# A change to a kernel

A Trainium2 kernel in raw Bass. Each change is traced through the code before it is run; then its result is given, and at the end why.

## The inputs

From the reference program:

~~~python
D_MODEL = 1024
BATCH = 1
SEQ = 512
DEPTH = 2
CTX_LEN = 256
GRID_W = 64
HEAD_DIM = 64
N_HEADS_A = 8
N_KV_A = 2
N_HEADS_B = 8
N_KV_B = 2
WINDOW = 128
BLOCK = 128
D_FF = -(-8 * D_MODEL // (3 * 256)) * 256
ROPE_THETA = 10000.0
NORM_EPS = 1e-6
NEG_INF = -1e30
Q_A = N_HEADS_A * HEAD_DIM
KV_A = N_KV_A * HEAD_DIM
Q_B = N_HEADS_B * HEAD_DIM
KV_B = N_KV_B * HEAD_DIM
IN_SIZES = (Q_A, KV_A, KV_A, Q_B, KV_B, KV_B, D_MODEL, D_MODEL)
IN_COLS = Q_A + 2 * KV_A + Q_B + 2 * KV_B + 2 * D_MODEL
ROPE_BASE = 10000.0
RW_HEADS = 4
RW_HEAD_DIM = 64
RW_DIM = RW_HEADS * RW_HEAD_DIM
RW_DECAY_RANK = 32
RW_A_RANK = 32
RW_V_RANK = 32
RW_GATE_RANK = 64
RW_GN_EPS = 64e-5
RW_IN = 3 * RW_DIM + RW_DECAY_RANK + RW_A_RANK + RW_GATE_RANK
RET_HEADS = 4
RET_HEAD_DIM = 64
RET_DIM = RET_HEADS * RET_HEAD_DIM
RET_CHUNK = 128
RET_IN = 4 * RET_DIM
MLA_HEADS = 8
MLA_NOPE = 64
MLA_ROPE = 32
MLA_V = 64
MLA_Q_RANK = 384
MLA_KV_RANK = 256
MLA_DIM = MLA_HEADS * MLA_V
ATTN_BLOCK = 128
def setup_inputs(seed=0):
    out = dict(first_inputs(seed))
    for name, value in second_inputs(seed + 1).items():
        if name != "x":
            out[name + "_2"] = value
    return out
def setup_inputs(seed=0):
    import zlib
    import numpy as np
    out = dict(_drawn_inputs(seed))
    spreads = {}
    factors = {'b_ada': 2.802,
     'norm1_g': 8.0,
     'norm2_g': 4.044,
     'q_norm_g': 8.0,
     'k_norm_g': 8.0,
     'sink_a': 8.0,
     'rw_w2_2': 3.706,
     'rw_a0_2': 3.879,
     'rw_k_k_2': 3.875,
     'rw_gn_w_2': 2.873,
     'rw_gn_b_2': 8.0,
     'rw_v0_2': 200.0,
     'mla_q_norm_2': 7.486,
     'mla_kv_norm_2': 4.463,
     'rw_v1_2': 8.0,
     'rw_v2_2': 8.0}
    for name, (base, spread) in spreads.items():
        noise = np.random.default_rng([zlib.crc32(name.encode()), seed]).standard_normal(out[name].shape)
        drawn = base * np.exp(spread * noise) if base else spread * noise
        out[name] = jnp.asarray(drawn.astype(out[name].dtype))
    for name, factor in factors.items():
        out[name] = (out[name] * factor).astype(out[name].dtype)
    return out
~~~

## The kernel

This version passes the check below. Parts that the changes do not touch are left out, as marked.

~~~python
from contextlib import ExitStack
import numpy as np
import concourse.bass as bass
from concourse import mybir
F32 = mybir.dt.float32
F32R = mybir.dt.float32r
I32 = mybir.dt.int32
ALU = mybir.AluOpType
ACT = mybir.ActivationFunctionType
AX_X = mybir.AxisListType.X
P = 128
D = 1024
KD = D // P
S = 512
C = 256
T = S + C
DEPTH = 2
HD = 64
# ... lines 19 to 25 left out
BANK = 512
UNIT = 1024
RING = 4
SPLIT = 2
ADA_COLS = 256
MOD_COLS = 56
Z_KA, Z_VA, Z_KB, Z_VB, Z_QA, Z_QB, Z_GA, Z_GB = 0, 1, 2, 3, 4, 8, 12, 20
# ... lines 33 to 37 left out
CHUNK = 64
# ... lines 39 to 59 left out
    at = 0
    for row, m in parts:
# ... lines 62 to 89 left out
        keys, queries = pair_order(2), order[pair_order(8)]
# ... lines 91 to 94 left out
        out.append(np.stack([gate, up], axis=1).reshape(-1, P, UNIT))
# ... lines 96 to 106 left out
        for part in range(2):
# ... lines 108 to 111 left out
        out.append(np.stack([gate, up], axis=1).reshape(-1, P, UNIT))
# ... lines 113 to 119 left out
    parts = {"final1": columns(a["final_norm_g"]), "final2": columns(a["final_norm_2"])}
# ... lines 121 to 145 left out
    same = (i[:, None] // HD) == (i[None, :] // HD)
    before = i[:, None] < i[None, :]
# ... lines 148 to 155 left out
    before, after = np.where(i[None, :] >= i[:, None], 0.0, NEG), np.where(i[None, :] <= i[:, None], 0.0, NEG)
# ... lines 157 to 166 left out
    row, to = (i % CHUNK)[:, None], np.arange(CHUNK)[None, :]
# ... lines 168 to 186 left out
    at, where, rows = 0, {}, []
# ... lines 188 to 194 left out
        self.sem, self.base = sem, 0
    def at(self, n):
        return self.base + n
class Chain:
    def __init__(self, sem):
        self.sem, self.base, self.step, self.loop = sem, 0, 0, None
    def link(self, engine, ins):
        self.step += 1
        ins.then_inc(self.sem, 1)
        value = self.base + self.step
        engine.wait_ge(self.sem, value if self.loop is None else self.loop + value)
    def enter(self, i, per):
        self.base, self.step = self.base + self.step, 0
        self.loop, self.per = i * per, per
    def leave(self, times):
        assert self.step == self.per, (self.step, self.per)
        self.base, self.step, self.loop = self.base + times * self.per, 0, None
class Gemm:
    def __init__(self, tiles, body, units, parts, segs):
        self.tiles, self.body, self.units, self.parts, self.segs = tiles, body, units, parts, segs
        self.turns = (tiles - 2) // body if (tiles - 2) // body >= 2 else 0
def build(nc, dram, where, where1, where2, where3, n_units):
    with ExitStack() as ctx:
        counts = []
        def count(name):
            counts.append(Count(ctx.enter_context(nc.semaphore(name))))
            return counts[-1]
# ... lines 222 to 224 left out
        def at(name, shape, offset=None, dt=F32):
            if offset is None:
                offset = place["end"]
                place["end"] += -(-4 * int(np.prod(shape[1:])) // 32) * 32
            return nc.alloc_sbuf_tensor_at(name, shape, dt, offset=offset, align_bytes=32), offset
        ring, _ = at("ring", [P, RING, UNIT])
        xL, _ = at("xL", [P, KD, S])
        xC, _ = at("xC", [P, KD, C])
        hL, h_at = at("hL", [P, KD, S])
        hC, _ = at("hC", [P, KD, C])
        low, _ = at("low", [P, KD * T], h_at, F32R)
        high, high_at = at("high", [P, KD * T], None, F32R)
        arena, arena_at = at("arena", [P, Z_TILES * T])
        arena_r, _ = at("arena_r", [P, Z_TILES * T], arena_at, F32R)
        small, _ = at("small", [P, sum(n for _, n in where.values())])
        const, _ = at("const", [P, sum(n for _, n in where1.values())])
        mod, _ = at("mod", [P, MOD_COLS, 2])
        gain, _ = at("gain", [P, 2, KD, 2])
        eps, _ = at("eps", [P, 2])
        stat, _ = at("stat", [P, 32])
        neg_sink, _ = at("neg_sink", [P, 8])
        keep, _ = at("keep", [P, SHIFTED])
        decay_end, _ = at("decay_end", [P, 2, S // CHUNK])
        tmp, _ = at("tmp", [P, 2, T])
        work, work_at = at("work", [P, 2, T])
        rstd, _ = at("rstd", [P, 2, T])
        vtok, _ = at("vtok", [P, T // P, 2 * P])
        w_high, _ = at("w_high", [P, SPLIT, UNIT], work_at, F32R)
# ... lines 253 to 258 left out
        high_f, _ = at("high_f", [P, KD * T], high_at)
        low_f, _ = at("low_f", [P, KD * T], h_at)
        inv_rms, _ = at("inv_rms", [P, S], cond_at)
        const3, _ = at("const3", [P, sum(n for _, n in where3.values())], cond_at + 4 * S)
        inverses, _ = at("inverses", [P, 4, 2, 4, CHUNK], scan_at)
        related, _ = at("related", [P, 4, 4, CHUNK], scan_at + 8192)
        end_mix, _ = at("end_mix", [P, 4, 4, 2, CHUNK], scan_at + 12288)
        states, _ = at("states", [P, S // CHUNK, 2, CHUNK], scan_at + 20480)
        early, _ = at("early", [P, 4, 4, CHUNK], h_at)
        reads, _ = at("reads", [P, 4, 4, CHUNK], h_at + 4096)
        start_mix, _ = at("start_mix", [P, 4, 4, 2, CHUNK], h_at + 8192)
        ps = ctx.enter_context(nc.psum_tensor("ps", [P, 8 * BANK], F32))
# ... lines 271 to 290 left out
        chain_v, chain_s, chain_g = chain("chain_v"), chain("chain_s"), chain("chain_g")
# ... lines 292 to 298 left out
        def con(name):
            at, n = where1[name]
            return const[:, at:at + n]
        def bank(n, w=BANK):
# ... lines 303 to 325 left out
        def split_unit(act, dve, v, c, i, turns, w_high=w_high, w_low=w_low, SPLIT=SPLIT):
            slot, place = (stream["split"] + c) % SPLIT, (stream["used"] + c) % RING
            if act:
                wait_unit(act, stream["used"] + c, turns, i)
                if i is not None or stream["split"] + c >= SPLIT:
                    act.wait_ge(split_used.sem, v + (stream["split"] + 1 - SPLIT))
                act.activation(w_high[:, slot, :], ring[:, place, :], ACT.Copy).then_inc(unit_high.sem, 1)
            if dve:
                dve.wait_ge(unit_high.sem, v + (stream["split"] + 1))
                dve.tensor_tensor(w_low[:, slot, :], ring[:, place, :], w_high[:, slot, :].bitcast(F32),
                                  ALU.subtract).then_inc(unit_free.sem, 1)
# ... lines 337 to 343 left out
        def gemm_tensor(pe, g, inner=(), late=None):
# ... lines 345 to 365 left out
            def beside(t):
# ... lines 367 to 431 left out
        def split_hidden(where_to):
            first = KF * T
            out = []
            if where_to == "both":
                after = 6
                for k in range(KF):
                    if k < after:
                        hi = arena_r[:, first + k * T:first + (k + 1) * T]
                    else:
                        half, n = divmod(k - after, 8)
                        hi = (high, low)[half][:, n * T:(n + 1) * T]
# ... lines 443 to 457 left out
        class Modulation:
# ... lines 459 to 504 left out
            def finish_columns(self, dve, groups, sets):
                c0, n = 2 * self.block0, 2 * self.blocks
                for s in range(2):
                    for h in range(2):
                        got = groups[:, 32 * h:32 * h + n].rearrange("p (b s) -> p b s", s=2)[:, :, s]
                        out = mod[:, c0:c0 + n, s].rearrange("p (b h) -> p b h", h=2)[:, :, h]
                        bias = col(f"b_ada{self.l}", c0, n).rearrange("p (b h) -> p b h", h=2)[:, :, h]
# ... lines 512 to 552 left out
        class Rows:
# ... lines 554 to 582 left out
            def vector_parts(self, dve, t):
                for m in self.by_tile.get(t, ()):
                    n, s = self.steps[m]
                    _, to, both = self.jobs[n]
# ... lines 587 to 622 left out
        with nc.Block() as block:
            @block.sync
            def _(sync):
                sync.dma_start(small[:, :], dram["small"]).then_inc(params_in.sem, 16)
                sync.dma_start(const[:, :], dram["const1"]).then_inc(params_in.sem, 16)
                sync.dma_start(cond[:, :, :], dram["cond"]).then_inc(params_in.sem, 16)
                sync.dma_start(xL[:, :, :], dram["x"]).then_inc(tokens_in.sem, 16)
                sync.dma_start(xC[:, :, :], dram["ctx"]).then_inc(tokens_in.sem, 16)
                first_mod.sync(sync)
                load_units(sync, RING)
                sync.wait_ge(params_in.sem, 48)
            @block.tensor
            def _(pe):
                pe.wait_ge(left_s.sem, 1)
                for t in range(first_mod.hooks):
                    if t == 1:
                        pe.wait_ge(squares_sum.sem, KD - 1)
                        for b, at, w in ((5, 0, S), (6, S, C)):
                            mm = pe.matmul(bank(b, w), con("mean_all"), tmp[:, 1, at:at + w], start=True, stop=True)
                        mm.then_inc(pe_ready.sem, 1)
                    first_mod.tensor_parts(pe, t)
# ... lines 644 to 665 left out
            def _(act):
# ... lines 667 to 674 left out
                act.activation(tmp[:, 0, :], ps[:, 5 * BANK:5 * BANK + T], ACT.Abs_reciprocal_sqrt,
                               bias=eps[:, 0:1]).then_inc(act_ready.sem, 1)
# ... lines 677 to 680 left out
        left_v.base, left_s.base, params_in.base = 2, 1, 48
        squares_in.base, squares_sum.base, pe_ready.base, act_ready.base = KD, KD - 1, 1, 1
        def stream_segs(both):
            return [(0, S, xL)] + ([(S, C, xC)] if both else [])
        def last_norm(gain_of):
            with nc.Block() as block:
                @block.tensor
                def _(pe):
                    mean_of_squares(pe, [(0, 0, S)])
                @block.scalar
                def _(act):
                    act.wait_ge(pe_ready.sem, pe_ready.at(1))
                    act.activation(rstd[:, 0, 0:S], bank(0), ACT.Abs_reciprocal_sqrt, bias=eps[:, 0:1]).then_inc(act_ready.sem, 1)
                @block.vector
                def _(dve):
                    dve.wait_ge(act_ready.sem, act_ready.at(1))
                    inverse_root(dve, rstd[:, 0, 0:S], bank(0), EPS, rstd[:, 1, 0:S])
                    for k in range(KD):
                        dve.scalar_tensor_tensor(xL[:, k, :], xL[:, k, :], gain_of(k), rstd[:, 0, 0:S], ALU.mult,
                                                 ALU.mult).then_inc(vec_ready.sem, 1)
                @block.sync
                def _(sync):
                    for k in range(0, KD, 2):
                        sync.wait_ge(vec_ready.sem, vec_ready.at(k + 2))
                        sync.dma_start(dram["out"][:, k:k + 2, :], xL[:, k:k + 2, :]).then_inc(out_sent.sem, 16)
                    sync.wait_ge(out_sent.sem, 16 * KD // 2)
        class Norm:
# ... lines 708 to 723 left out
            def scalar(self, act, gemms, first):
                act.wait_ge(pe_ready.sem, pe_ready.at(1))
                act.activation(tmp[:, 0, 0:self.total], self.mean, ACT.Abs_reciprocal_sqrt,
                               bias=eps[:, 0:1]).then_inc(act_ready.sem, 1)
# ... lines 728 to 806 left out
        class LateNorm:
# ... lines 808 to 812 left out
            def high(self, act, k, own):
                act.activation(self.halves(k)[0], xL[:, k, :], ACT.Copy, scale=self.gain_of(k)).then_inc(high_ready.sem, 1)
            def low(self, dve, k, own):
                hi, lo = self.halves(k)
                dve.wait_ge(high_ready.sem, high_ready.at(own + k + 1))
                dve.scalar_tensor_tensor(lo, xL[:, k, :], self.gain_of(k), hi.bitcast(F32), ALU.mult,
                                         ALU.subtract).then_inc(low_ready.sem, 1)
            def squares(self, act, t):
# ... lines 821 to 823 left out
                for n, scale in enumerate((1.0, self.twice(t))):
# ... lines 825 to 828 left out
                    act.activation(dst, xL[:, t, :], ACT.Square, scale=scale).then_inc(squares_in.sem, 1)
# ... lines 830 to 839 left out
            def tensor(self, pe):
# ... lines 841 to 845 left out
                pe.matmul(bank(7), con("mean_all"), inv_rms[:, :], start=True, stop=True).then_inc(pe_ready.sem, 1)
            def scalar(self, act):
                if self.twice:
                    act.wait_ge(vec_ready.sem, vec_ready.at(1))
                    act.activation(inv_rms[:, :], bank(7), ACT.Abs_reciprocal_sqrt).then_inc(act_ready.sem, 1)
                    act.activation(first_root[:, :], bank(6), ACT.Abs_reciprocal_sqrt, bias=eps[:, 0:1]).then_inc(act_ready.sem, 1)
                else:
                    act.wait_ge(pe_ready.sem, pe_ready.at(1))
                    act.activation(inv_rms[:, :], bank(7), ACT.Abs_reciprocal_sqrt, bias=eps[:, 0:1]).then_inc(act_ready.sem, 1)
# ... lines 855 to 1005 left out
                def _(sync):
                    run(sync, "sync", stages, saved)
                @block.tensor
                def _(pe):
                    run(pe, "tensor", stages, saved)
                @block.vector
                def _(dve):
                    run(dve, "vector", stages, saved)
                @block.scalar
                def _(act):
                    run(act, "scalar", stages, saved)
                @block.gpsimd
                def _(pool):
                    run(pool, "gpsimd", stages, saved)
# ... lines 1020 to 1031 left out
        class ToZ(Evict):
# ... lines 1033 to 1036 left out
            def scalar(self, act, g, t, c):
                if g.on_scalar:
                    wait_tile(act, g, t)
                    act.activation(z[:, bass.ds(t + g.z0, 1), S:T].rearrange("p a t -> p (a t)"),
                                   bank(4 * (c % 2) + 1, C), ACT.Copy).then_inc(left_s.sem, 1)
# ... lines 1042 to 1052 left out
        class Heads:
# ... lines 1054 to 1057 left out
            values = {3: (Z_VA, 2), 5: (Z_VB, 2)}
# ... lines 1059 to 1076 left out
                        mm = pe.transpose(ps[:, b * BANK + n * P:b * BANK + n * P + P], z[:, tile, n * P:n * P + P], con("ident"))
# ... lines 1078 to 1091 left out
            def scalar_parts(self, act, t):
                if t - 1 in self.values:
                    tile, b = self.values[t - 1]
                    act.wait_ge(values_turned.sem, values_turned.at(1 + (tile == Z_VB)))
                    act.activation(z[:, tile, :], ps[:, b * BANK:b * BANK + T], ACT.Copy).then_inc(values_out.sem, 1)
# ... lines 1097 to 1103 left out
                if t - 2 in self.normed:
# ... lines 1105 to 1109 left out
                    act.activation(self.root[:, 0:w], ps[:, self.SUM * BANK:self.SUM * BANK + w], ACT.Abs_reciprocal_sqrt,
                                   bias=eps[:, 0:1]).then_inc(root_out.sem, 1)
            def vector_parts(self, dve, t):
# ... lines 1113 to 1131 left out
                if t in self.turned:
                    m, tile = self.of_turn.index(t), self.turned[t]
                    if tile in self.normed.values():
                        dve.wait_ge(normed_out.sem, normed_out.at(list(self.normed.values()).index(tile) + 1))
# ... lines 1136 to 1145 left out
            def gpsimd(self, pool):
                for m, tile in enumerate(self.turned.values()):
                    x = z[:, tile, 0:S]
                    pool.wait_ge(turn_sin.sem, turn_sin.at(m + 1))
                    chain_g.link(pool, pool.tensor_tensor(x, x, con("cos1"), ALU.mult))
                    pool.tensor_tensor(x, x, tmp[:, m % 2, 0:S], ALU.add).then_inc(turn_out.sem, 1)
            def finish(self):
                for c, n in ((values_turned, 2), (values_out, 2), (sq_out, 5), (mean_in, 5), (mean_read, 5), (root_out, 5), (normed_out, 5),
                             (turn_sin, 10), (turn_out, 10)):
                    c.base += n
        scores_in, max_out, exp_out, probs_out = (count(n) for n in ("scores_in", "max_out", "exp_out", "probs_out"))
# ... lines 1157 to 1163 stand in the diff
                return e * 1024 + (i % 2 * BANK if pairs[i]["keys"] <= BANK else 0)
            def clear_of(i):
                if i and (pairs[i]["keys"] > BANK or pairs[i - 1]["keys"] > BANK):
                    return i
                return max(0, i - 1)
            def sinks(i):
                return sum(pair["sink"] is not None for pair in pairs[:i])
            def begun(i):
                def count(i):
                    small = [pair["keys"] <= BANK for pair in pairs[i:i + 2]]
                    return min(n, i + 1 + (small == [True, True]))
# ... lines 1175 to 1177 left out
            with nc.Block() as block:
                @block.sync
                def _(sync):
                    for part in beside:
                        part.sync_parts(sync)
                @block.tensor
                def _(pe):
                    def scores(i):
                        pair = pairs[i]
                        for e in range(2):
                            if clear_of(i):
                                pe.wait_ge(exp_out.sem, exp_out.at(2 * (clear_of(i) - 1) + e + 1))
                            if pair["wide"] or e:
                                for c in range(len(pair["scores"][0])):
                                    for f in ((e,) if pair["wide"] else (0, 1)):
                                        q, k, at, w = pair["scores"][f][c]
                                        to = scores_at(i, f) + at
                                        mm = pe.matmul(ps[:, to:to + w], q, k, start=True, stop=True)
                                if pair["wide"]:
                                    mm.then_inc(scores_in.sem, 1)
                        if not pair["wide"]:
                            mm.then_inc(scores_in.sem, 2)
                    def turn(j):
                        pair = pairs[j]
                        tiles = pair["keys"] // P
                        for e in range(2):
                            pe.wait_ge(probs_out.sem, probs_out.at(2 * j + e + 1))
                            if j:
                                pe.wait_ge(turned_out.sem, turned_out.at(2 * j))
                            for m in range(tiles):
                                to = turned_at(j, e) + m * P
                                mm = pe.transpose(ps[:, to:to + P], probs[:, j % 3, e, m * P:m * P + P], con("ident"))
                            mm.then_inc(turned_in.sem, 1)
                    def values(j):
                        pair = pairs[j]
                        pe.wait_ge(turned_out.sem, turned_out.at(2 * j + 2))
                        if beside:
                            pe.wait_ge(heads_out.sem, heads_out.at(j + 1))
                        elif j:
                            pe.wait_ge(heads_copied.sem, heads_copied.at(j))
                        tiles = pair["keys"] // P
# ... lines 1219 to 1223 left out
                        mm.then_inc(heads_in.sem, 1)
# ... lines 1225 to 1236 left out
                def _(dve):
                    def maxima(i):
                        pair = pairs[i]
                        st, keys = stat[:, 8 * (i % 4):8 * (i % 4) + 8], pair["keys"]
                        for e in range(2):
                            dve.wait_ge(scores_in.sem, scores_in.at(2 * i + e + 1))
# ... lines 1243 to 1248 left out
                            if pair["sink"] is not None:
                                dve.tensor_scalar(st[:, 2 + e:3 + e], st[:, e:e + 1], -scale, pair["sink"][e][1],
                                                  ALU.mult, ALU.min).then_inc(max_out.sem, 1)
                            else:
                                dve.tensor_scalar(st[:, 2 + e:3 + e], st[:, e:e + 1], -scale, None,
                                                  ALU.mult).then_inc(max_out.sem, 1)
                    def normalize(j):
                        pair, st = pairs[j], stat[:, 8 * (j % 4):8 * (j % 4) + 8]
                        dve.wait_ge(exp_out.sem, exp_out.at(2 * j + 2))
                        if pair["sink"] is not None:
                            dve.wait_ge(sinks_out.sem, sinks_out.at(sinks(j + 1)))
                            chain_v.link(dve, dve.tensor_tensor(st[:, 4:6], st[:, 4:6], st[:, 6:8], ALU.add))
                        chain_v.link(dve, dve.reciprocal(st[:, 4:6], st[:, 4:6]))
# ... lines 1262 to 1275 stand in the diff
                        for m in begun(i):
                            maxima(m)
                        for part in beside:
                            part.vector_parts(dve, i)
                @block.scalar
                def _(act):
                    def copy(j, e):
                        keys = pairs[j]["keys"]
                        act.wait_ge(turned_in.sem, turned_in.at(2 * j + 2))
                        act.activation(probs[:, j % 3, e, 0:keys], ps[:, turned_at(j, e):turned_at(j, e) + keys],
                                       ACT.Copy).then_inc(turned_out.sem, 1)
                    def exponent(i, e):
                        pair, st = pairs[i], stat[:, 8 * (i % 4):8 * (i % 4) + 8]
                        keys = pair["keys"]
                        act.wait_ge(max_out.sem, max_out.at(2 * i + e + 1))
                        if i >= 3:
                            act.wait_ge(heads_in.sem, heads_in.at(i - 2))
                        act.activation(probs[:, i % 3, e, 0:keys], ps[:, scores_at(i, e):scores_at(i, e) + keys],
                                       ACT.Exp, bias=st[:, 2 + e:3 + e], scale=scale,
                                       accum_out=st[:, 4 + e:5 + e]).then_inc(exp_out.sem, 1)
                    def sink(i):
                        pair, st = pairs[i], stat[:, 8 * (i % 4):8 * (i % 4) + 8]
                        for e in range(2):
                            ins = act.activation(st[:, 6 + e:7 + e], pair["sink"][e][0], ACT.Exp, bias=st[:, 2 + e:3 + e])
                        ins.then_inc(sinks_out.sem, 1)
                    def heads(j):
                        act.wait_ge(heads_in.sem, heads_in.at(j + 1))
                        return act.activation(pairs[j]["y"], ps[:, O_AT:O_AT + P], ACT.Copy)
                    def clear():
                        return act.activation(ps[:, O_AT:O_AT + P], con("ident"), ACT.Copy, scale=0.0)
                    if beside:
                        clear().then_inc(heads_out.sem, 1)
                    for i in range(n + 2):
                        if i < n:
                            exponent(i, 0)
                            exponent(i, 1)
                            if pairs[i]["sink"] is not None:
                                sink(i)
                        if i == n:
                            split_unit(act, None, 0, 0, None, 0)
# ... lines 1316 to 1324 stand in the diff
                                part.scalar_parts(act, i)
                            if beside:
                                act.wait_ge(heads_copied.sem, heads_copied.at(i - 1))
                                clear().then_inc(heads_out.sem, 1)
                            if i == n:
                                split_unit(act, None, 1, 1, None, 0)
                @block.gpsimd
                def _(pool):
                    def split(y, hi, lo):
                        chain_g.link(pool, pool.tensor_copy(hi, y))
                        pool.tensor_tensor(lo, y, hi.bitcast(F32), ALU.subtract)
                    for parts in more:
                        split(*parts)
                    for j, pair in enumerate(pairs):
                        pool.wait_ge(heads_copied.sem, heads_copied.at(j + 1))
                        split(pair["y"], *pair["halves"])
            for part in beside:
                part.finish()
            heads_copied.base += n
            heads_out.base += bool(beside)
            sinks_out.base += sinks(n)
# ... lines 1346 to 1351 stand in the diff
            ctx_tiles = [S // P, S // P + 1]
            def v_of(branch, e, tiles):
                return [z[:, (Z_VA, Z_VB)[branch], m * P + e * HD:m * P + e * HD + HD] for m in tiles]
            for pair in range(4):
                sink = [(col(f"sink{l}", pair + 4 * e), neg_sink[:, pair + 4 * e:pair + 4 * e + 1]) for e in range(2)]
                for n in range(S // P):
# ... lines 1358 to 1360 left out
                    scores = [[(z[r, Z_QA + pair, n * P:n * P + P], z[r, Z_KA, near[0] * P:near[0] * P + w], 0, w),
                               (z[r, Z_QA + pair, n * P:n * P + P], z[r, Z_KA, S:T], w, C)] +
                              [(z[r, Z_QA + pair, n * P:n * P + P], z[r, Z_KA, m * P:m * P + P], w + C, P) for m in after]
                              for r in halves]
                    keys = w + C + len(after) * P
                    first = 0 if n else P
# ... lines 1367 to 1374 stand in the diff
                for n in range(C // P if l == 0 else 0):
                    for branch, (zq, zk) in enumerate(((Z_QA, Z_KA), (Z_QB, Z_KB))):
                        own.append({"scores": [[(z[r, zq + pair, S + n * P:S + n * P + P], z[r, zk, S:T], 0, C)] for r in halves],
                                    "mask": None, "keys": C, "wide": False, "sink": sink if branch == 0 else None,
                                    "y": hC[:, 4 * branch + pair, n * P:n * P + P],
                                    "halves": (z_r[:, zq + pair, S + n * P:S + n * P + P],
                                               loC[:, 4 * branch + pair, n * P:n * P + P]),
                                    "values": [v_of(branch, e, ctx_tiles) for e in range(2)]})
            return pairs + own
# ... lines 1384 to 1524 left out
        def gemm(tiles, body, units, parts, segs, split, on_scalar=False):
# ... lines 1526 to 1528 left out
        def mlp(both, gate, normed, halves, after, beside=None, later=None, also=()):
# ... lines 1530 to 1589 left out
        def place_at(first, n=1):
            return arena[:, first:first + n * UNIT]
        cond0 = place_at(Z_GB * T + 5 * T - 2 * UNIT, 2)
        rows0 = Rows(row_jobs[:3 * KD],
                     {1: 2, 2: 2, 3: 4, 4: 4, 5: 2, 6: 4, 7: 2, 8: 4, 9: 1, 10: 3, 11: 2, 12: 3, 13: 1, 14: 4, 15: 1, 16: 3, 17: 4, 18: 2},
                     cond0, [place_at(Z_GB * T + 5 * T - 4 * UNIT + n * UNIT) for n in range(2)], ps[:, 6 * BANK:8 * BANK], 1,
                     [(19, 0, 2 * KD, 3 * KD, 2 * KD, 2, 1)], True, 18)
# ... lines 1597 to 1603 stand in the diff
                                          ([(None, z_r[:, Z_QA + k, S:T], loC[:, k, :])] if both else []) for k in range(KD)])
            out = gemm(KD, 4, 1, K8, segments(both), [sums.halves(k, both) for k in range(KD)])
            out.z0 = 0
            merge.z0 = 0
            cond1, cond2 = place_at(0, 2), place_at(KF * T - 2 * UNIT, 2)
            rows1 = Rows(row_jobs[3 * KD:] + later[:4], {t: 3 for t in range(KD)}, cond1,
# ... lines 1610 to 1627 left out
        def flat(m):
            return m.rearrange("p a t -> p (a t)")
# ... lines 1630 to 1633 left out
        W_L, W_LW, W_A, W_G, W_KK, W_KP = (pair_array(n) for n in range(6))
# ... lines 1635 to 1639 left out
        class Prepare(Evict):
# ... lines 1641 to 1647 left out
            def scalar(self, act, g, t, c):
                if t < SHIFTED:
# ... lines 1650 to 1652 left out
                    act.activation(tmp[:, t % 2, 1:S + 1], z2[:, t, :], ACT.Copy,
                                   scale=col(f"mu{self.l}", t)).then_inc(mixed.sem, 1)
# ... lines 1655 to 1704 left out
            def scalar_parts(self, act, t):
# ... lines 1706 to 1721 left out
                elif t == 5:
# ... lines 1723 to 1726 left out
                    if l > 0:
                        act.wait_ge(v_rank.sem, v_rank.at(1))
                        act.activation(self.rank_v, ps[0:RW_V, 1 * BANK:2 * BANK], ACT.Copy).then_inc(v_in.sem, 1)
# ... lines 1730 to 1740 left out
                elif t in (14, 15, 17, 18):
                    n = (14, 15, 17, 18).index(t)
                    dst, scale = ((t0, 1.0), (t1, 1.0), (t0, -1.0), (t1, 1.0))[n]
                    act.wait_ge(expo_in.sem, expo_in.at(n + 1))
                    act.activation(dst, dst if n in (0, 3) else W_L, ACT.Exp, scale=scale).then_inc(expo_out.sem, 1)
            def tables(self, tile):
                return (cos_mla, sin_mla) if tile == Z2_KR else (cos_ret, sin_ret)
            def turn(self, dve, t):
                m, tile = list(self.turned).index(t), self.turned[t]
                dve.wait_ge(left_v.sem, left_v.at(tile + 1))
                if m >= 2:
                    dve.wait_ge(turn_out.sem, turn_out.at(m - 1))
                for q in range(4):
                    here, there = slice(32 * q, 32 * q + 32), slice(32 * (q ^ 1), 32 * (q ^ 1) + 32)
                    ins = dve.tensor_tensor(tmp[there, m % 2, 0:S], z2[here, tile, :], self.tables(tile)[1][here, :], ALU.mult)
                ins.then_inc(turn_sin.sem, 1)
# ... lines 1757 to 1762 left out
            def vector_parts(self, dve, t):
# ... lines 1764 to 1810 left out
                elif t == 13:
                    dve.tensor_tensor(t0, W_L, W_LW, ALU.subtract).then_inc(expo_in.sem, 2)
# ... lines 1813 to 1819 left out
                elif t == 16:
# ... lines 1821 to 1824 left out
                    for n in range(2):
                        by_chunk = W_L[:, n, :].rearrange("p (c t) -> p c t", t=CHUNK)
                        end = by_chunk[:, :, CHUNK - 1:CHUNK].to_broadcast([P, S // CHUNK, CHUNK])
# ... lines 1828 to 1855 left out
        class Latents:
# ... lines 1857 to 1876 left out
            def root(self, act, m):
# ... lines 1878 to 1880 left out
                act.activation(self.places(m)[2], bank(self.BANK_AT), ACT.Abs_reciprocal_sqrt, bias=eps[:, 0:1],
                               scale=D / (P * self.groups[m][1])).then_inc(lat_root.sem, 1)
# ... lines 1883 to 1902 left out
        def rwkv_scan(l):
# ... lines 1904 to 1916 left out
            end = whole(W_KP).rearrange("p (q j t) -> p q j t", j=2, t=CHUNK)
            by_chunk = W_L.rearrange("p j (n c t) -> p c n j t", n=tiles, c=2)
            chunks = 2 * tiles
            PRODUCTS, TOKENS, PARTS, LEVELS, EARLY, READS = (2, 4, 6), 0, 2, 4, 6, 0
            SOLVED, STEPS, CHAIN_AT = (7, 7, 7, 2), (6, 6, 4, 2), 6 * BANK + 384
            def mask(name, times=4):
# ... lines 1923 to 1935 left out
            with nc.Block() as block:
# ... lines 1937 to 2098 left out
                def _(pool):
                    for n in range(tiles):
                        pool.wait_ge(mats_out.sem, mats_out.at(3 * n + 1))
                        every = inverses[:, n].rearrange("p k h t -> p (k h) t")
                        pool.tensor_tensor(every, every, mask("eye", 8), ALU.add).then_inc(eye_out.sem, 1)
# ... lines 2104 to 2234 left out
        def mixers(l):
# ... lines 2236 to 2268 left out
            with nc.Block() as block:
                @block.sync
                def _(sync):
                    load_units(sync, u0 + 5 + RING)
                @block.tensor
                def _(pe):
# ... lines 2275 to 2311 left out
                    def turn(src, b):
                        for n in range(tiles):
                            for j in range(2):
                                at = b * BANK + (2 * n + j) * P
                                mm = pe.transpose(ps[:, at:at + P], src[:, j, n * P:n * P + P], con("ident"))
                        mm.then_inc(ret_tok.sem, 1)
                    def scores(half):
                        for n in (2 * half, 2 * half + 1):
                            for j in range(2):
                                for e in range(2):
                                    at = (SCORES[half] + e) * BANK + (2 * (n % 2) + j) * P
                                    mm = pe.matmul(ps[:, at:at + P], K[halves[e], j, n * P:n * P + P],
                                                   Q[halves[e], j, n * P:n * P + P], start=True, stop=True)
                        mm.then_inc(ret_s.sem, 1)
# ... lines 2326 to 2381 left out
                def _(pool):
                    late = lambda m: m[:, :, P:S].rearrange("p j (n t) -> p j n t", t=P)
                    decay = con2("q_decay").rearrange("p (j t) -> p j t", j=2).unsqueeze(2).to_broadcast([P, 2, tiles - 1, P])
                    def queries_cos(m):
                        wait_up(pool, ROTATE[m])
                        pool.tensor_tensor(rope_x[:, m, :], rope_x[:, m, :], cos_mla, ALU.mult).then_inc(rope_cos.sem, 1)
                    pool.tensor_tensor(late(q_late), late(Q), decay, ALU.mult).then_inc(ret_q.sem, 1)
                    queries_cos(0)
                    queries_cos(1)
                @block.scalar
                def _(act):
# ... lines 2393 to 2395 left out
                    def shared(e):
# ... lines 2397 to 2525 left out
        def second_projection(l, normed, beside=None):
# ... lines 2527 to 2553 left out
    parts = constants2()
# ... lines 2555 to 2580 left out
~~~

## The check

Each version is built for the chip and then run in the instruction-level simulator with its race detector on. The run must end, and the outputs must be finite and agree with the reference within bounds. A version can fail by a data race, a semaphore race, a deadlock, NaN or inf, wrong values, a read of memory that it has not written, or a refusal by the build. The simulator fills memory that was never written with NaN and refuses most reads of bytes that still belong to an earlier tile.

## Change 1, to the kernel above

~~~diff
--- before.py
+++ after.py
@@ -1157,7 +1157,7 @@
         sinks_out, heads_copied = count("sinks_out"), count("heads_copied")
         turned_in, turned_out, heads_in, heads_out = (count(n) for n in ("turned_in", "turned_out", "heads_in", "heads_out"))
         probs = at("probs", [P, 3, 2, T], high_at)[0]
-        def attention(pairs, scale, beside=(), more=(), heads_on_vector=False):
+        def attention(pairs, scale, beside=(), more=()):
             n = len(pairs)
             T_AT, O_AT = 2048, 3584 + 384
             def scores_at(i, e):
@@ -1262,14 +1262,9 @@
                         for e in range(2):
                             p = probs[:, j % 3, e, 0:pair["keys"]]
                             dve.tensor_scalar(p, p, st[:, 4 + e:5 + e], None, ALU.mult).then_inc(probs_out.sem, 1)
-                    def heads(j):
-                        dve.wait_ge(heads_in.sem, heads_in.at(j + 1))
-                        dve.tensor_copy(pairs[j]["y"], ps[:, O_AT:O_AT + P]).then_inc(heads_copied.sem, 1)
                     for i in range(n + 3):
                         if 0 <= i - 1 < n:
                             normalize(i - 1)
-                        if heads_on_vector and i >= 3:
-                            heads(i - 3)
                         if i == n:
                             split_unit(None, dve, 0, 0, None, 0)
                             split_unit(None, dve, 1, 1, None, 0)
@@ -1316,9 +1311,7 @@
                         if 0 <= i - 1 < n:
                             copy(i - 1, 0)
                             copy(i - 1, 1)
-                        if heads_on_vector and i == n + 1:
-                            split_unit(act, None, 1, 1, None, 0)
-                        if i >= 2 and not heads_on_vector:
+                        if i >= 2:
                             ins = heads(i - 2)
                             ins.then_inc(heads_copied.sem, 1)
                             for part in beside:
@@ -1346,6 +1339,166 @@
             for c, m in ((scores_in, 2), (max_out, 2), (exp_out, 2), (probs_out, 2), (turned_in, 2), (turned_out, 2),
                          (heads_in, 1), (heads_out, int(bool(beside)))):
                 c.base += m * n
+        def attention_by_bank(pairs, scale, heads_on_vector=False):
+            n = len(pairs)
+            T_AT, O_AT = 6 * BANK, 7 * BANK
+            chunks = [-(-2 * pair["keys"] // BANK) for pair in pairs]
+            chunk0 = [sum(chunks[:i]) for i in range(n + 1)]
+            def scores_at(i, e):
+                return (i % 2) * 3 * BANK + e * (T if pairs[i]["keys"] > BANK else BANK)
+            def sinks(i):
+                return sum(pair["sink"] is not None for pair in pairs[:i])
+            def flat(i):
+                return probs[:, i % 3].rearrange("p e t -> p (e t)")
+            def of_head(i, e):
+                return flat(i)[:, e * pairs[i]["keys"]:(e + 1) * pairs[i]["keys"]]
+            def chunk(i, c):
+                return c * BANK, min((c + 1) * BANK, 2 * pairs[i]["keys"])
+            with nc.Block() as block:
+                @block.tensor
+                def _(pe):
+                    def scores(i):
+                        pair = pairs[i]
+                        if i >= 2:
+                            pe.wait_ge(exp_out.sem, exp_out.at(2 * (i - 2) + 2))
+                        for c in range(len(pair["scores"][0])):
+                            for f in ((0, 1) if c % 2 == 0 else (1, 0)):
+                                q, k, at, w = pair["scores"][f][c]
+                                to = scores_at(i, f) + at
+                                mm = pe.matmul(ps[:, to:to + w], q, k, start=True, stop=True)
+                        mm.then_inc(scores_in.sem, 2)
+                    def turn(j, c):
+                        first, end = chunk(j, c)
+                        pe.wait_ge(probs_out.sem, probs_out.at(2 * j + (1 if end <= pairs[j]["keys"] else 2)))
+                        if chunk0[j] + c:
+                            pe.wait_ge(turned_out.sem, turned_out.at(chunk0[j] + c))
+                        for at in range(first, end, P):
+                            to = T_AT + at - first
+                            mm = pe.transpose(ps[:, to:to + P], flat(j)[:, at:at + P], con("ident"))
+                        mm.then_inc(turned_in.sem, 1)
+                    def values(j):
+                        pair = pairs[j]
+                        pe.wait_ge(turned_out.sem, turned_out.at(chunk0[j + 1]))
+                        if j:
+                            pe.wait_ge(heads_copied.sem, heads_copied.at(j))
+                        tiles = pair["keys"] // P
+                        for m in range(tiles):
+                            for e in range(2):
+                                mm = pe.matmul(ps[e * HD:e * HD + HD, O_AT:O_AT + P], pair["values"][e][m],
+                                               of_head(j, e)[:, m * P:m * P + P], start=(m == 0), stop=(m == tiles - 1))
+                        mm.then_inc(heads_in.sem, 1)
+                    scores(0)
+                    scores(1)
+                    for i in range(1, n + 2):
+                        j = i - 1
+                        if j < n:
+                            turn(j, 0)
+                        if i + 1 < n:
+                            scores(i + 1)
+                        if j < n and chunks[j] > 1:
+                            turn(j, 1)
+                        if j >= 1:
+                            values(j - 1)
+                        if j < n and chunks[j] > 2:
+                            turn(j, 2)
+                @block.vector
+                def _(dve):
+                    def maxima(i):
+                        pair = pairs[i]
+                        st, keys = stat[:, 8 * (i % 4):8 * (i % 4) + 8], pair["keys"]
+                        dve.wait_ge(scores_in.sem, scores_in.at(2 * i + 2))
+                        for e in range(2):
+                            part = ps[:, scores_at(i, e):scores_at(i, e) + keys]
+                            if pair["mask"] is not None:
+                                chain_v.link(dve, dve.tensor_tensor_reduce(
+                                    part, part, pair["mask"], 1.0, -3e38, ALU.add, ALU.max, st[:, e:e + 1]))
+                            else:
+                                chain_v.link(dve, dve.tensor_reduce(st[:, e:e + 1], part, AX_X, ALU.max))
+                            if pair["sink"] is not None:
+                                dve.tensor_scalar(st[:, 2 + e:3 + e], st[:, e:e + 1], -scale, pair["sink"][e][1],
+                                                  ALU.mult, ALU.min).then_inc(max_out.sem, 1)
+                            else:
+                                dve.tensor_scalar(st[:, 2 + e:3 + e], st[:, e:e + 1], -scale, None,
+                                                  ALU.mult).then_inc(max_out.sem, 1)
+                    def normalize(j):
+                        pair, st = pairs[j], stat[:, 8 * (j % 4):8 * (j % 4) + 8]
+                        dve.wait_ge(exp_out.sem, exp_out.at(2 * j + 2))
+                        if pair["sink"] is not None:
+                            dve.wait_ge(sinks_out.sem, sinks_out.at(sinks(j + 1)))
+                            chain_v.link(dve, dve.tensor_tensor(st[:, 4:6], st[:, 4:6], st[:, 6:8], ALU.add))
+                        chain_v.link(dve, dve.reciprocal(st[:, 4:6], st[:, 4:6]))
+                        for e in range(2):
+                            p = of_head(j, e)
+                            dve.tensor_scalar(p, p, st[:, 4 + e:5 + e], None, ALU.mult).then_inc(probs_out.sem, 1)
+                    def heads(j):
+                        dve.wait_ge(heads_in.sem, heads_in.at(j + 1))
+                        dve.tensor_copy(pairs[j]["y"], ps[:, O_AT:O_AT + P]).then_inc(heads_copied.sem, 1)
+                    maxima(0)
+                    for i in range(n + 3):
+                        if 0 <= i - 1 < n:
+                            normalize(i - 1)
+                        if i == n:
+                            split_unit(None, dve, 0, 0, None, 0)
+                            split_unit(None, dve, 1, 1, None, 0)
+                        if heads_on_vector and i >= 3:
+                            heads(i - 3)
+                        if i + 1 < n:
+                            maxima(i + 1)
+                @block.scalar
+                def _(act):
+                    def copy(j, c):
+                        first, end = chunk(j, c)
+                        act.wait_ge(turned_in.sem, turned_in.at(chunk0[j] + c + 1))
+                        act.activation(flat(j)[:, first:end], ps[:, T_AT:T_AT + end - first], ACT.Copy).then_inc(turned_out.sem, 1)
+                    def exponent(i, e):
+                        pair, st = pairs[i], stat[:, 8 * (i % 4):8 * (i % 4) + 8]
+                        act.wait_ge(max_out.sem, max_out.at(2 * i + e + 1))
+                        if i >= 3:
+                            act.wait_ge(heads_in.sem, heads_in.at(i - 2))
+                        act.activation(of_head(i, e), ps[:, scores_at(i, e):scores_at(i, e) + pair["keys"]],
+                                       ACT.Exp, bias=st[:, 2 + e:3 + e], scale=scale,
+                                       accum_out=st[:, 4 + e:5 + e]).then_inc(exp_out.sem, 1)
+                    def sink(i):
+                        pair, st = pairs[i], stat[:, 8 * (i % 4):8 * (i % 4) + 8]
+                        for e in range(2):
+                            ins = act.activation(st[:, 6 + e:7 + e], pair["sink"][e][0], ACT.Exp, bias=st[:, 2 + e:3 + e])
+                        ins.then_inc(sinks_out.sem, 1)
+                    def heads(j):
+                        act.wait_ge(heads_in.sem, heads_in.at(j + 1))
+                        act.activation(pairs[j]["y"], ps[:, O_AT:O_AT + P], ACT.Copy).then_inc(heads_copied.sem, 1)
+                    for i in range(n + 2):
+                        j = i - 1
+                        if i < n:
+                            exponent(i, 0)
+                        if 0 <= j < n:
+                            copy(j, 0)
+                        if i < n:
+                            exponent(i, 1)
+                        if i == n:
+                            split_unit(act, None, 0, 0, None, 0)
+                        if 0 <= j < n and chunks[j] > 1:
+                            copy(j, 1)
+                        if i < n and pairs[i]["sink"] is not None:
+                            sink(i)
+                        if i >= 2 and not heads_on_vector:
+                            heads(i - 2)
+                        if 0 <= j < n and chunks[j] > 2:
+                            copy(j, 2)
+                        if i == n:
+                            split_unit(act, None, 1, 1, None, 0)
+                @block.gpsimd
+                def _(pool):
+                    for j, pair in enumerate(pairs):
+                        y, (hi, lo) = pair["y"], pair["halves"]
+                        pool.wait_ge(heads_copied.sem, heads_copied.at(j + 1))
+                        chain_g.link(pool, pool.tensor_copy(hi, y))
+                        pool.tensor_tensor(lo, y, hi.bitcast(F32), ALU.subtract)
+            heads_copied.base += n
+            sinks_out.base += sinks(n)
+            turned_in.base += chunk0[n]
+            turned_out.base += chunk0[n]
+            for c, m in ((scores_in, 2), (max_out, 2), (exp_out, 2), (probs_out, 2), (heads_in, 1)):
+                c.base += m * n
         def pairs1(l):
             pairs, own = [], []
             halves = (slice(0, HD), slice(HD, 2 * HD))
@@ -1367,8 +1520,8 @@
                     pairs.append({"scores": scores, "mask": con("mask_band")[:, first:first + keys], "keys": keys,
                                   "wide": False, "sink": sink, "y": hL[:, pair, n * P:n * P + P], "halves": (z_r[:, Z_QA + pair, n * P:n * P + P], loL[:, pair, n * P:n * P + P]),
                                   "values": [v_of(0, e, near + ctx_tiles + after) for e in range(2)]})
-                    pairs.append({"scores": [[(z[r, Z_QB + pair, n * P:n * P + P], z[r, Z_KB, 0:S], 0, S),
-                                              (z[r, Z_QB + pair, n * P:n * P + P], z[r, Z_KB, S:T], S, C)] for r in halves],
+                    pairs.append({"scores": [[(z[r, Z_QB + pair, n * P:n * P + P], z[r, Z_KB, a:b], a, b - a) for a, b in parts]
+                                             for r, parts in zip(halves, (((0, S), (S, T)), ((0, C), (C, T))))],
                                   "mask": None, "keys": T, "wide": False, "sink": None, "y": hL[:, 4 + pair, n * P:n * P + P],
                                   "halves": (z_r[:, Z_QB + pair, n * P:n * P + P], loL[:, 4 + pair, n * P:n * P + P]),
                                   "values": [v_of(1, e, range(T // P)) for e in range(2)]})
@@ -1597,7 +1750,7 @@
         project([input_projection(0, Shifted(lambda k, s: gain[:, 0, k, s:s + 1], lambda k, s: mod[:, k, s:s + 1]), [CondRows(cond0, 0), rows0])])
         for l in range(DEPTH):
             both = l == 0
-            attention(pairs1(l), HD ** -0.5, heads_on_vector=True)
+            attention_by_bank(pairs1(l), HD ** -0.5)
             sums = Merge()
             merge = gemm(KD, 4, 1, [[(0, k, k) for k in range(4)], [(0, 4 + k, 4 + k) for k in range(4)]],
                          segments(both), [[(None, z_r[:, Z_QA + k, 0:S], loL[:, k, :])] +
~~~

### Trace

1. Hunks in order.
- `attention` loses `heads_on_vector`, its vector `heads` and the scalar branch tied to it.
- New `attention_by_bank`: scores in PSUM banks 0-5, turns in bank 6 (`T_AT = 6 * BANK`), head outputs in bank 7. Probabilities are packed by `flat`/`of_head` in `probs`. It uses the counters scores_in, max_out, exp_out, probs_out, turned_in, turned_out, heads_in, heads_copied and sinks_out.
- `pairs1`: the wide branch-B pair splits its keys as (0,512),(512,768) for half 0 and (0,256),(256,768) for half 1.
- The layer loop calls `attention_by_bank(pairs1(l), HD ** -0.5)`, so heads go to the scalar engine.

2. Does a removed wait leave a consumer open? Heads formerly left on the vector engine. Now the scalar `heads(j)` waits `heads_in.at(j + 1)` and increments heads_copied once, and gpsimd waits `heads_copied.at(j + 1)`. The count per pair is one, matching `heads_copied.base += n`. Other callers of `attention` are in omitted lines, so whether one names the removed keyword cannot be seen.

3. Do matmul outputs cross a bank? For keys 768, i=1: base 1536. Half 0 writes 1536..2048 (bank 3) and 2048..2304 (bank 4). Half 1 starts at 1536+768=2304 and writes 2304..2560 (bank 4) and 2560..3072 (bank 5). None crosses. A three-tile band pair has keys 256+256+128=640 if the omitted `near` and `after` lines give those tiles. Half 1, relative to its base, then writes 768..1024, 1024..1280 and 1280..1408, also legal. Keys 512 and 256 use one bank per half.

4. Do the two row tiles (partitions 0-63 and 64-127) meet in the shared middle bank? The order `((0, 1) if c % 2 == 0 else (1, 0))` gives, for 768: f0 bank 3, f1 bank 4, f1 bank 5, f0 bank 4. Between the two bank-4 writes stands another matmul on f1's rows. The Trainium skill's TensorE page says matmuls start and end in program order, so f0's bank-4 write starts only after f1's bank-5 one has begun, and that one needs the rows f1's bank-4 stream used. This leaves a narrow margin, with no semaphore, but the streams are separated.

5. Chunk arithmetic. Keys 768 and 640 give 3 chunks, 512 gives 2, 256 gives 1. For 640 the chunks are 0..512, 512..1024, 1024..1280. Chunk 0 needs only head 0 (`end <= pairs[j]["keys"]`, 512<=640), the others wait 2j+2. For 256 the single chunk ends at 512>256 and waits for both. Copy writes back the same `flat` columns after turned_in, and a head-1 normalisation in flight lies at columns ≥ keys, so the bytes are disjoint.

6. Bank 6 reuse: `turn` waits `turned_out.at(chunk0[j] + c)`, meaning every earlier copy is done; `copy` waits `chunk0[j] + c + 1`. With pair 0 of 2 chunks, turn(1,0) waits 2 and copy(1,0) waits 3. The bases advance by `chunk0[n]`, which agrees.

7. Bank 7: `values(j)` waits heads_copied j and all of its own copies. Its two groups occupy partitions 0-63 and 64-127, different quadrants, so each `start=(m == 0)` clears only its own bits. The scalar read waits heads_in. Ordered both ways.

8. Deadlock, middle trip i=5. PE: turn(4,0), scores(6), turn(4,1), values(3), turn(4,2). Scalar: exponent(5,0), copy(4,0), exponent(5,1), copy(4,1), sink if any, heads(3), copy(4,2). scores(6) needs the exponents of 4, already issued in trip 4. turn(4,1) needs copy(4,0), which precedes it. heads(3) needs values(3), whose waits are copy(3,2) and heads(2), both from trip 4. exponent(5,0) needs heads_in for values(2), in PE trip 4. Vector: normalize(4), then maxima(6), whose scores follow turn(4,0). Last trips: at i=n+1 PE does values(n-1) and scalar does heads(n-1). The vector's split_unit at i=n waits for scalar work that no vector head copy gates. No cycle.

9. Slot reuse. `probs` slot i%3: exponent(i) waits `heads_in.at(i - 2)`, so values(i-3) has finished. `stat` slot i%4: maxima(i+1) follows normalize(i-1), whose exp_out wait covers pair i-3. Sinks are awaited before they are added. Both hold.

10. Reuse of score banks by PE: scores(i) waits both exponents of i-2, and each of those waited for its maximum. So PE never writes under a reader.

11. Scalar against vector on the score banks. `maxima(i)` handles e=0, increments max_out, then e=1. `exponent(i, 0)` waits only `max_out.at(2 * i + 1)`. With the former `e * 1024` the heads lay in separate banks. Now take i=1: head 0 is 1536..2304, banks 3 and 4, and head 1 is 2304..3072, banks 4 and 5. After max_out reaches 3 the scalar engine may read bank 4 columns 0..255, while the vector engine runs `tensor_reduce` on bank 4 columns 256..511 over the same 128 partitions.

12. Is there another order? maxima(1) is issued in vector trip 0, right after maxima(0). On the scalar queue exponent(1,0) follows exponent(0,0), exponent(0,1) and sink(0), none of which waits for the second maximum of pair 1. The count 4 is awaited only by `exponent(1, 1)`. Nothing orders the two accesses.

13. The masked 640 case would be stronger: `tensor_tensor_reduce(part, part, ...)` writes 768..1408 (relative), banks 1 and 2, while exponent(i,0) reads 0..640, banks 0 and 1. The Trainium skill's PSUM page says that ScalarE and VectorE on one bank × quadrant collide even at disjoint columns, reads against reads included, and that such pairs must be guarded by bank.

14. Operand legality: transposes and the copies out of PSUM are F32, the vector ops have at most one PSUM input each, and gpsimd touches only SBUF. Every `probs` column read was written by an exponent first. No refusal or unwritten read appears.

15. Weighing. Bytes, counts and slots agree. The unguarded sharing of the middle bank between `exponent(i, 0)` and the second half of `maxima(i)` recurs for every 768-key pair and is met first at pair 1. The row-tile reuse of step 4 is a lesser risk. The forecast is a PSUM bank conflict between scalar and vector. The remaining doubt is whether timing or the detector exposes it.

Verdict before the run: it fails with a data race (chance of passing: 42 in 100).

### Result

The version failed with a data race.

~~~text
PsumBankConflict: PSUM bank conflict (core 0): PE WRITE(ps) and the earlier PE WRITE(ps) both use PSUM bank 4, partitions 0-31, and nothing orders them: the earlier instruction is PE instruction #1442 and engine PE is only synchronized with PE instructions through #1434. PSUM collision: two Tensor Engine matmuls from different row tiles (stationary operands at SBUF partitions 64 and 0, tiling mode 64x128) write the same PSUM bank quadrant (partitions 0-127 and 0-127) without ordering. The PE array runs different row tiles of one tiling mode concurrently; on trn2 this is NRT error 1004 (PSUM_COLLISION) at 4 or more fp32 columns per matmul and silently wrong sums at 1-2 columns.
Prior Instruction I-2532 :  PE Matmult out=[dt.float32@ps_set+2304:[[4096, 128], [1, 256]]] in=[dt.float32@arena_56_set+1377792:[[21504, 64], [1, 256]], dt.float32@arena_56_set+1382400:[[21504, 64], [1, 128]]] start_tensor_calc=True stop_tensor_calc=True tile_size=(64, 128) tile_position=(64, 0) 
Current Instruction I-2534 :  PE Matmult out=[dt.float32@ps_set+2048:[[4096, 128], [1, 256]]] in=[dt.float32@arena_56_set+2048:[[21504, 64], [1, 256]], dt.float32@arena_56_set+6144:[[21504, 64], [1, 128]]] start_tensor_calc=True stop_tensor_calc=True tile_size=(64, 128) tile_position=(0, 0)  update:S[scores_in]+=2
~~~

## Trying a fix

The message names two TensorE writes to bank 4: I-2532 at column 2304, operands at partition 64, and I-2534 at 2048, partition 0. For pair 1, `scores_at(1, 0)` is 1536 and `scores_at(1, 1)` is 2304, so these are head 1 chunk 0 and head 0 chunk 1. The new `e * (T if ...)` packing makes the heads share a bank; the matmul between them is no wait. Row tiles run concurrently, so step 4's queue-order argument fails. A 640-key pair likely repeats this at 512. Two such pairs need all six banks, so the repair must order rather than move: count head 1's first matmul and make TensorE wait before head 0 enters the shared bank. Step 11's `exponent`/`maxima` overlap there needs the second maximum awaited too.

~~~diff
--- before.py
+++ after.py
@@ -1366,6 +1366,10 @@
                                 q, k, at, w = pair["scores"][f][c]
                                 to = scores_at(i, f) + at
+                                if f == 0 and at >= BANK:
+                                    pe.wait_ge(scores_in.sem, scores_in.at(2 * i + 1))
                                 mm = pe.matmul(ps[:, to:to + w], q, k, start=True, stop=True)
-                        mm.then_inc(scores_in.sem, 2)
+                                if pair["keys"] > BANK and c == 0 and f == 1:
+                                    mm.then_inc(scores_in.sem, 1)
+                        mm.then_inc(scores_in.sem, 1 if pair["keys"] > BANK else 2)
                     def turn(j, c):
                         first, end = chunk(j, c)
@@ -1453,5 +1457,5 @@
                     def exponent(i, e):
                         pair, st = pairs[i], stat[:, 8 * (i % 4):8 * (i % 4) + 8]
-                        act.wait_ge(max_out.sem, max_out.at(2 * i + e + 1))
+                        act.wait_ge(max_out.sem, max_out.at(2 * i + 2))
                         if i >= 3:
                             act.wait_ge(heads_in.sem, heads_in.at(i - 2))
~~~

Head 1's only write to the shared bank is now complete before head 0 writes there, and each pair still adds two to `scores_in`, so the bases hold. The wait counts an increment issued earlier on the same queue, so it cannot deadlock. ScalarE starts only after both maxima, which need no exponent of the same pair. The remaining risks are the left-out shapes of the band pairs and a fault elsewhere that the early stop hid; a pass is the likelier outcome. Chance of passing: 82 in 100.

The patched version passed the check.

The run confirms that the patched version passes, though it was not run on a chip. The patch cures the fault and keeps the packing. `max_out.at(2 * i + 2)` adds more order than needed for pairs of 512 or 256 keys, whose heads have separate banks; there it gives up exponent against second maximum. That hunk was not tested alone. The 640-key shape rests on left-out lines, as the cause's "likely" admits.

## Why change 1 failed

The deciding rule is in the message and on the Trainium skill's PSUM page: different row tiles may not write one PSUM bank at the same time, and software must order them. A matmul's own increment fires at its completion, so a wait on it is such an order. In `attention` the offset `e * 1024` gave each head its own banks. Whether the two writes to bank 4, with one matmul between them, overlap in time on a chip was not run.

The trace in hindsight. The trace forecast a failure and got the outcome by a wrong cause: steps 11 to 13 and 15 blamed scalar against vector. Step 4 found the reported pair, then closed it falsely: "but the streams are separated". Step 15 is false in "a lesser risk": this conflict is the reported one, and it comes before `maxima(1)`, which waits for scores_in. `attention_by_bank` neither waits on nor increments `heads_out`, and does not advance its base. The scalar/vector overlap stands in the failing code by the PSUM page, but no run showed it; in the patched version `exponent` waits for `max_out.at(2 * i + 2)`. Step 3 is loose in "relative to its base": its ranges for half 1 at 640 keys count from the base of the pair, `scores_at(i, 0)`, while half 1 itself starts 768 columns later. Steps 2 and 3 leaned in part on left-out lines.

To carry over. When matmuls from different row tiles of one tiling mode write the same quadrant of one PSUM bank, at whatever columns, look for a semaphore order between them, direct or through another engine, or an explicit drain, because queue order and an intervening matmul are not accepted as order. Then check that the accesses of different engines to that bank and quadrant are ordered too, reads against reads included.
